# A change to a kernel

A Trainium2 kernel in raw Bass. Each change is traced through the code before it is run; then its result is given, and at the end why.

## The inputs

From the reference program:

~~~python
D_MODEL = 1024
BATCH = 1
SEQ = 256
DEPTH = 2
GRID_W = 64
CTX_LEN = 256
ROPE_BASE = 10000.0
EPS = 1e-6
N_MOD = 6
N_EVEN = (DEPTH + 1) // 2
N_ODD = DEPTH // 2
ATTN_BLK = 128
CONV_W = 4
CONV_PAD = (2, 1)
MLA_HEADS = 8
MLA_NOPE = 64
MLA_ROPE = 32
MLA_QK = MLA_NOPE + MLA_ROPE
MLA_V = 64
MLA_Q_RANK = 384
MLA_KV_RANK = 256
LRU_WIDTH = 512
LRU_BLOCKS = 8
LRU_BLOCK_DIM = LRU_WIDTH // LRU_BLOCKS
LRU_C = 8.0
AB_IN = MLA_Q_RANK + MLA_KV_RANK + MLA_ROPE + 2 * LRU_WIDTH
AB_OUT = MLA_HEADS * MLA_V + LRU_WIDTH
SWA_HEADS = 8
SWA_KV_HEADS = 2
SWA_HD = 64
WINDOW = 128
SSD_HEADS = 8
SSD_HD = 64
SSD_INNER = SSD_HEADS * SSD_HD
SSD_STATE = 128
SSD_GROUPS = 2
SSD_CHUNK = 128
SSD_CONV_DIM = SSD_INNER + 2 * SSD_GROUPS * SSD_STATE
CD_IN = SWA_HEADS * SWA_HD + 2 * SWA_KV_HEADS * SWA_HD + SSD_INNER + SSD_CONV_DIM + 2 * SSD_HEADS
CD_OUT = SWA_HEADS * SWA_HD + SSD_INNER
N_EXPERTS = 32
N_GROUPS = 4
EXPERTS_PER_GROUP = N_EXPERTS // N_GROUPS
TOP_K = 2
~~~

The reference program's inputs, by name, type and shape:

~~~text
x: float32 [1, 256, 1024]
c: float32 [1, 1024]
ctx: float32 [1, 256, 1024]
c_ctx: float32 [1024]
ada_w: float32 [2, 1024, 6144]
ada_b: float32 [2, 6144]
norm1_g: float32 [2, 1024]
norm2_g: float32 [2, 1024]
ab_w_in: float32 [1, 1024, 1696]
ab_w_out: float32 [1, 1024, 1024]
mla_q_norm_g: float32 [1, 384]
mla_w_q_up: float32 [1, 384, 768]
mla_kv_norm_g: float32 [1, 256]
mla_w_kv_up: float32 [1, 256, 1024]
mla_q_head_g: float32 [1, 96]
mla_k_head_g: float32 [1, 96]
lru_conv_w: float32 [1, 4, 512]
lru_conv_b: float32 [1, 512]
lru_w_a: float32 [1, 2, 8, 64, 64]
lru_b_a: float32 [1, 2, 512]
lru_w_x: float32 [1, 2, 8, 64, 64]
lru_b_x: float32 [1, 2, 512]
lru_lambda: float32 [1, 2, 512]
cd_w_in: float32 [1, 1024, 2320]
cd_w_out: float32 [1, 1024, 1024]
swa_q_head_g: float32 [1, 64]
swa_k_head_g: float32 [1, 64]
swa_sink: float32 [1, 8]
ssd_conv_w: float32 [1, 4, 1024]
ssd_conv_b: float32 [1, 1024]
ssd_a_log: float32 [1, 2, 8]
ssd_dt_bias: float32 [1, 2, 8]
ssd_d: float32 [1, 2, 8]
ssd_norm_g: float32 [1, 512]
router_w: float32 [1024, 32]
router_b: float32 [32]
moe_w_gate: float32 [2, 32, 1024, 512]
moe_w_up: float32 [2, 32, 1024, 512]
moe_w_down: float32 [2, 32, 512, 1024]
~~~

## The kernel

This version passes the check below. Parts that the changes do not touch are left out, as marked.

~~~python
import numpy as np
from contextlib import ExitStack
import concourse.bass as bass
from concourse import mybir
F32 = mybir.dt.float32
I32 = mybir.dt.int32
U32 = mybir.dt.uint32
ALU = mybir.AluOpType
ACT = mybir.ActivationFunctionType
AX = mybir.AxisListType
P = 128
D = 1024
KC = D // P
# ... lines 14 to 19 left out
BANK = 512
QR, KVR, RP = 384, 256, 32
NH, NOPE, QK, VD = 8, 64, 96, 64
# ... lines 23 to 27 left out
NE, NG, EPG, TOPK, DE = 32, 4, 8, 2, 512
MB = 32
# ... lines 30 to 33 left out
class Chain:
    def __init__(self, engine, sem):
        self.engine, self.sem, self.n = engine, sem, 0
    def step(self, ins):
        self.n += 1
        ins.then_inc(self.sem, 1)
        self.engine.wait_ge(self.sem, self.n)
    def go(self, ins):
        self.n += 1
        ins.then_inc(self.sem, 1)
    def wait(self):
        self.engine.wait_ge(self.sem, self.n)
def cut(region, offset, *dims):
    n = int(np.prod(dims))
    flat = region[:, offset:offset + n]
    if len(dims) == 1:
        return flat
    names = "abcd"[:len(dims)]
    spec = f"p ({' '.join(names)}) -> p {' '.join(names)}"
    return flat.rearrange(spec, **{k: v for k, v in zip(names[1:], dims[1:])})
class Core:
    def __init__(self, nc, ctx, ins, outs):
        self.nc, self.ctx, self.i, self.o = nc, ctx, ins, outs
        self.n_sem, self.stage_sems = 0, []
        def sb(name, n, dt=F32, rows=P):
            return ctx.enter_context(nc.sbuf_tensor("sb_" + name, [rows, n], dt))
        self.ring = [sb("ring0", 12288), sb("ring1", 12288)]
        self.x_flat = sb("x", NT * D)
        self.h_flat = sb("h", NT * D)
        self.ht_flat = sb("ht", NT * D)
        self.scr = sb("scratch", 15360)
        self.x = cut(self.x_flat, 0, NT, D)
        self.h = cut(self.h_flat, 0, NT, D)
        self.ht = cut(self.ht_flat, 0, KC, T)
        self.ident = sb("ident", P)
        self.cols_ab = sb("cols_ab", 49)
        self.cols_cd = sb("cols_cd", 44)
        self.stat = sb("stat", 184)
        self.bound = sb("bound", 2 * NE + 2, I32, 1)
        self.slot = sb("slot", 2 * NT, U32)
        self.wsel = sb("wsel", 2 * NT)
        self.ps = [ctx.enter_context(nc.psum_tensor(f"bank{b}", [P, BANK], F32)) for b in range(8)]
        self.mod = nc.dram_tensor("mod", [2, 2 * NMOD * D], F32).ap()
        self.sorted_out = nc.dram_tensor("sorted_out", [(MAXB[0] + 1) * MB, D], F32).ap()
        self.act_chain = Chain(nc.scalar, self.sem("act_chain"))
        self.dve_chain = Chain(nc.vector, self.sem("dve_chain"))
        self.pool_chain = Chain(nc.gpsimd, self.sem("pool_chain"))
        self.stage_sems = []
    def sem(self, name):
        self.n_sem += 1
        handle = self.nc.alloc_semaphore(name=f"{name}_{self.n_sem}")
        self.stage_sems.append(handle)
        return handle
    def done_semaphores(self, keep):
        done = [x for x in self.stage_sems if x not in keep]
        self.stage_sems = list(keep)
        return done
    def bank(self, b, *dims):
        return cut(self.ps[b], 0, *dims)
    def hold_clock(self, out, n):
        width = out.shape[1] // P
        for _ in range(n):
            self.nc.tensor.matmul(out.rearrange("p (a f) -> p a f", f=P), self.ident[:],
                                  self.ident[:].unsqueeze(1).to_broadcast([P, width, P]), start=True, stop=True, skip_group_check=True)
class Modulation:
    CH = NMOD * D // BANK
    Q = P // 32
    def __init__(self, c, segments, ring, tables, condk):
        self.c, self.segments = c, segments
        self.chunks = [(layer, ch) for layer, lo, hi in segments for ch in range(lo, hi)]
        self.n = len(self.chunks)
        self.ring = [cut(r, at, KC, BANK) for r, at in ring]
        self.scales = [a for a, (_, ch) in enumerate(self.chunks) if ch // 2 % 3 == 1]
        self.bias = tables[:, 0:self.n * P]
        self.gain = tables[:, self.n * P:(self.n + len(self.scales)) * P]
        self.n_loads = self.Q * (len(segments) + len(self.scales) // 2)
        self.condk = cut(condk, 0, KC, 32)
        self.silu = cut(c.stat, 160, 2, KC)
    def preset_tables(self, done):
        self.c.nc.gpsimd.memset(self.bias, 0.0).then_inc(done, 1)
        self.c.nc.gpsimd.memset(self.gain, 1.0).then_inc(done, 1)
    def spread_columns(self, done):
        step, v = self.c.dve_chain.step, self.c.nc.vector
        step(v.memset(self.condk[:, :, :], 0.0))
        for s in range(2):
            step(v.tensor_copy(self.condk[:, :, s], self.silu[:, s, :]))
        self.c.nc.vector.sem_inc(done, 1)
    def load_weights(self, engine, a, done):
# ... lines 122 to 127 stand in the diff
        i, Q = self.c.i, self.Q
        for q in range(Q):
            at = 0
            for layer, lo, hi in self.segments:
                src = i["ada_b"][layer].rearrange("(ch q n) -> q ch n", q=Q, n=P)[q]
                engine.dma_start(self.rows_of(self.bias, q, at, at + hi - lo), src[lo:hi].partition_broadcast(2)).then_inc(done, 16)
                at += hi - lo
            for pair in range(len(self.scales) // 2):
                layer, ch = self.chunks[self.scales[2 * pair]]
                src = i[f"norm{ch // 6 + 1}_g"][layer].rearrange("(ch q n) -> q ch n", q=Q, n=P)[q]
                engine.dma_start(self.rows_of(self.gain, q, 2 * pair, 2 * pair + 2), src.partition_broadcast(2)).then_inc(done, 16)
    def product(self, a, bank, part=0):
        w = self.ring[a % len(self.ring)]
        for k in range(KC):
            for q in range(self.Q):
                last = self.c.nc.tensor.matmul(self.c.ps[bank][32 * q:32 * q + 32, part * P:part * P + P], self.condk[:, k, :], w[:, k, q * P:(q + 1) * P],
                                               start=k == 0, stop=k == KC - 1)
        return last
    def finish(self, a, bank, done, part=0):
        v = self.c.nc.vector
        row = self.bias[:, a * P:(a + 1) * P]
        last = v.tensor_tensor(row, self.c.ps[bank][:, part * P:part * P + P], row, ALU.add)
        if a in self.scales:
            self.c.dve_chain.step(last)
            g = self.scales.index(a)
            last = v.scalar_tensor_tensor(row, row, 1.0, self.gain[:, g * P:(g + 1) * P], ALU.add, ALU.mult)
        last.then_inc(done, 1)
    def store(self, engine, done):
        for q in range(self.Q):
            at = 0
            for layer, lo, hi in self.segments:
                dst = self.c.mod[:, layer * NMOD * D:(layer + 1) * NMOD * D].rearrange("s (ch q n) -> q s ch n", q=self.Q, n=P)[q]
                engine.dma_start(dst[:, lo:hi], self.rows_of(self.bias, q, at, at + hi - lo)).then_inc(done, 16)
                at += hi - lo
def first_stage(c, md, first_chunk, other_chunks):
    nc, i = c.nc, c.i
    cond_in, cond_ready, columns = c.sem("cond_in"), c.sem("cond_ready"), c.sem("cond_columns")
    loaded, rows_t = c.sem("setup_loaded"), c.sem("rows_transposed")
    ab, cd = c.ring[1][0:49, 0:P], c.ring[1][0:44 + 3 * KC, P:2 * P]
    vectors = [(ab[0:16, :], i["lru_conv_w"].rearrange("a w (m p) -> (a w m) p", p=P)),
               (ab[16:20, :], i["lru_conv_b"].rearrange("a (m p) -> (a m) p", p=P)),
               (ab[20:28, :], i["lru_b_a"].rearrange("a d (m p) -> (a d m) p", p=P)),
               (ab[28:36, :], i["lru_b_x"].rearrange("a d (m p) -> (a d m) p", p=P)),
               (ab[36:44, :], i["lru_lambda"].rearrange("a d (m p) -> (a d m) p", p=P)),
               (ab[44:47, :], i["mla_q_norm_g"].rearrange("a (m p) -> (a m) p", p=P)),
               (ab[47:49, :], i["mla_kv_norm_g"].rearrange("a (m p) -> (a m) p", p=P)),
               (cd[0:32, :], i["ssd_conv_w"].rearrange("a w (m p) -> (a w m) p", p=P)),
               (cd[32:40, :], i["ssd_conv_b"].rearrange("a (m p) -> (a m) p", p=P)),
               (cd[40:44, :], i["ssd_norm_g"].rearrange("a (m p) -> (a m) p", p=P)),
               (cd[44:44 + 2 * KC, :], i["ada_b"][0, 0:2 * D].rearrange("(m p) -> m p", p=P)),
               (cd[44 + 2 * KC:44 + 3 * KC, :], i["norm1_g"][0].rearrange("(m p) -> m p", p=P))]
    modcol, norm_cols = cut(c.scr, 12288, 2, 2, KC), c.scr[:, 12320:12320 + 3 * KC]
    shift_b, scale_b, gain = (norm_cols[:, j * KC:(j + 1) * KC] for j in range(3))
    streams = [(c.ident[:], i["ident"]), (c.x[:, 0:LT, :], i["x"].rearrange("b (t p) d -> p (b t) d", p=P)),
               (c.x[:, LT:NT, :], i["ctx"].rearrange("b (t p) d -> p (b t) d", p=P))]
    n_setup = 16 * (len(vectors) + len(streams))
    w_in = [c.sem(f"ada_w_in{a}") for a in range(md.n)]
    cond = cut(c.ht_flat, 0, 2, KC)
    product, rows_out, rows_turned, shift_ready, scale_ready = (
        c.sem(x) for x in ("ada_product", "ada_rows_copied", "ada_rows_turned", "shift_columns", "scale_columns"))
    rows_copied = c.sem("columns_copied")
    W = LT * P
    ss, eps = c.stat[:, 0:NT], c.stat[:, NT:NT + 1]
    rows = cut(c.ring[0], 0, md.n, P)
    eps_set, means, roots, scaled, turned = (c.sem(x) for x in ("eps_set", "square_means", "roots_ready", "rows_scaled", "x_turned"))
    ORDER = (3, 0, 1, 2)
    def turned_count(s, b):
        return b + 1 if s == 0 else 4 + ORDER.index(b) + 1
    def row_part(a):
        return c.ps[a % 2][:, a // 2 * P:(a // 2 + 1) * P]
    def turned_rows(slot):
        return c.ps[2][:, slot * 2 * P:(slot + 1) * 2 * P].rearrange("p (k r) -> p k r", k=KC)[:, :, 0:2]
    def columns_of(slot):
        return modcol[:, :, slot, :].rearrange("p s k -> p k s")
    def both(col):
        return col.unsqueeze(2).to_broadcast([P, KC, 2])
    with nc.Block() as block:
        @block.sync
        def _(sp):
# ... lines 207 to 213 stand in the diff
        @block.scalar
        def _(act):
            for dst, src in streams + vectors:
                act.dma_start(dst, src).then_inc(loaded, 16)
            act.wait_ge(cond_in, 32)
            nc.scalar.activation(md.silu[:, :, :], cond[:, :, :], ACT.Silu).then_inc(cond_ready, 1)
            act.wait_ge(eps_set, 1)
            nc.scalar.activation(c.stat[:, NT + 1:NT + 2], eps, ACT.Sqrt)
            act.wait_ge(loaded, n_setup)
            for s in range(2):
                for t in range(s * LT, (s + 1) * LT):
                    nc.scalar.activation(c.h[:, t, :], c.x[:, t, :], ACT.Square, scale=D ** -0.5, accum_out=ss[:, t:t + 1]).then_inc(means, 1)
                act.wait_ge(means, (s + 1) * LT)
                of_stream = ss[:, s * LT:(s + 1) * LT]
                nc.scalar.activation(of_stream, of_stream, ACT.Sqrt, bias=eps).then_inc(roots, 1)
            act.wait_ge(shift_ready, 1)
            act.wait_ge(scale_ready, 2)
            for s in range(2):
                for b in (0, 2):
                    act.wait_ge(turned, turned_count(s, b))
                    for k in (2 * b, 2 * b + 1):
                        nc.scalar.activation(c.ht[:, k, s * W:(s + 1) * W], c.bank(4 * (1 - s) + b, 2, W)[:, k % 2, :], ACT.Identity,
                                             bias=modcol[:, s, 0, k:k + 1], scale=modcol[:, s, 1, k:k + 1])
# ... lines 237 to 244 stand in the diff
                                 skip_group_check=True).then_inc(rows_turned, 1)
            def turn(s, b):
                for t in range(s * LT, (s + 1) * LT):
                    pe.wait_ge(scaled, t + 1)
                    for k in (2 * b, 2 * b + 1):
                        last = nc.tensor.transpose(c.bank(4 * (1 - s) + b, 2, LT, P)[:, k % 2, t % LT, :], c.h[:, t, k * P:(k + 1) * P], c.ident[:])
                last.then_inc(turned, 1)
            pe.wait_ge(columns, 1)
            product_of(0)
            product_of(1)
            pe.wait_ge(loaded, n_setup)
            nc.tensor.transpose(c.ps[7][:, 0:49], ab, c.ident[0:49, 0:49])
            nc.tensor.transpose(c.ps[7][:, 64:108 + 3 * KC], cd, c.ident[0:44 + 3 * KC, 0:44 + 3 * KC]).then_inc(rows_t, 1)
            turn_rows(0)
            turn_rows(1)
            pe.wait_ge(rows_copied, 3)
            for b in range(4):
# ... lines 262 to 272 stand in the diff
            turn(1, 2)
        @block.vector
        def _(dve):
            step, v = c.dve_chain.step, nc.vector
            v.memset(eps, EPS).then_inc(eps_set, 1)
# ... lines 278 to 284 stand in the diff
            dve.wait_ge(rows_t, 1)
            v.tensor_copy(c.cols_ab[:], c.ps[7][:, 0:49]).then_inc(rows_copied, 1)
            v.tensor_copy(c.cols_cd[:], c.ps[7][:, 64:108]).then_inc(rows_copied, 1)
            v.tensor_copy(norm_cols, c.ps[7][:, 108:108 + 3 * KC]).then_inc(rows_copied, 1)
            dve.wait_ge(rows_copied, 3)
            step(v.tensor_scalar(scale_b, scale_b, 1.0, None, ALU.add))
            for s in range(2):
                of_stream = ss[:, s * LT:(s + 1) * LT]
                dve.wait_ge(roots, s + 1)
                step(v.reciprocal(of_stream, of_stream))
                for t in range(s * LT, (s + 1) * LT):
                    v.tensor_scalar(c.h[:, t, :], c.x[:, t, :], ss[:, t:t + 1], None, ALU.mult).then_inc(scaled, 1)
            dve.wait_ge(rows_turned, 2)
            v.tensor_tensor(columns_of(0), turned_rows(0), both(shift_b), ALU.add).then_inc(shift_ready, 1)
            copy_rows(2)
            copy_rows(3)
            dve.wait_ge(rows_turned, 4)
            v.tensor_tensor(columns_of(1), turned_rows(1), both(scale_b), ALU.add).then_inc(scale_ready, 1)
            dve.wait_ge(scale_ready, 1)
            v.tensor_tensor(columns_of(1), columns_of(1), both(gain), ALU.mult).then_inc(scale_ready, 1)
            dve.wait_ge(scale_ready, 2)
            for s in range(2):
                for b in ((1, 3), (3, 1))[s]:
                    dve.wait_ge(turned, turned_count(s, b))
                    for k in (2 * b, 2 * b + 1):
                        v.tensor_scalar(c.ht[:, k, s * W:(s + 1) * W], c.bank(4 * (1 - s) + b, 2, W)[:, k % 2, :],
                                        modcol[:, s, 1, k:k + 1], modcol[:, s, 0, k:k + 1], ALU.mult, ALU.add)
def mod_row(c, stream, layer, slot, n=1):
    at = (layer * NMOD + slot) * D
    return c.mod[stream, at:at + n * D].partition_broadcast(P)
def load_chunk(c, sp, w_dram, w_in, chunk_of, ch):
    c0, n = chunk_of[ch]
    sp.dma_start(cut(c.ring[1], (ch % 3) * KC * BANK, KC, n),
                 w_dram.rearrange("o (k p) n -> p (o k) n", k=KC)[:, :, c0:c0 + n]).then_inc(w_in[ch % 3], 16)
def softplus_head(c, x, e):
    nc, step = c.nc, c.dve_chain.step
    step(nc.vector.tensor_scalar(e, x, -1.0, None, ALU.mult))
    step(nc.vector.tensor_tensor(e, e, x, ALU.min))
def softplus_tail(c, x, e, s, m):
    nc, step = c.nc, c.dve_chain.step
    step(nc.vector.tensor_scalar(s, e, 2.0, None, ALU.add))
    step(nc.vector.reciprocal(s, s))
    step(nc.vector.tensor_tensor(e, e, s, ALU.mult))
    step(nc.vector.tensor_tensor(s, e, e, ALU.mult))
    step(nc.vector.tensor_scalar(m, s, 1.0 / 17, 1.0 / 15, ALU.mult, ALU.add))
    for q in (13, 11, 9, 7, 5, 3, 1):
        step(nc.vector.tensor_tensor(m, m, s, ALU.mult))
        step(nc.vector.tensor_scalar(m, m, 1.0 / q, None, ALU.add))
    step(nc.vector.tensor_tensor(m, m, e, ALU.mult))
    step(nc.vector.tensor_scalar(x, x, 0.0, None, ALU.max))
    step(nc.vector.scalar_tensor_tensor(x, m, 2.0, x, ALU.mult, ALU.add))
def row_bcast(ap, n=P):
    return ap[0].partition_broadcast(n)
def conv_channels(c, dst, src, m, w_cols, b_col, width, streams=2):
    nc, step = c.nc, c.dve_chain.step
    out, src = dst[:, m, :].rearrange("p (s t) -> p s t", s=2)[:, 0:streams], src[:, m, 0:streams]
    step(nc.vector.tensor_scalar(out, src[:, :, 0:SEQ], w_cols[0], b_col, ALU.mult, ALU.add))
    for w in range(1, width):
        step(nc.vector.scalar_tensor_tensor(out, src[:, :, w:w + SEQ], w_cols[w], out, ALU.mult, ALU.add))
def zero_pads(c, padded, chunks):
    for j in range(chunks):
        c.pool_chain.step(c.nc.gpsimd.memset(padded[:, j, :, 0:2], 0.0))
        c.pool_chain.step(c.nc.gpsimd.memset(padded[:, j, :, SEQ + 2:SEQ + 4], 0.0))
def rope_with_gain(c, w, turns, t, t1, t2, heads, f):
    nc, step = c.nc, c.dve_chain.step
    v = w.rearrange("p h (a two f) -> p h a two f", a=2, two=2)
    x1, x2 = v[:, :, :, 0, :], v[:, :, :, 1, :]
    (cos1, sin1), (cos2, sin2) = ([turns[:, two, cs * LT + t].unsqueeze(1).to_broadcast([P, heads, 2, f]) for cs in range(2)] for two in range(2))
    step(nc.vector.tensor_tensor(t1, x1, sin1, ALU.mult))
    step(nc.vector.tensor_tensor(t2, x2, sin2, ALU.mult))
    step(nc.vector.tensor_tensor(x1, x1, cos1, ALU.mult))
    step(nc.vector.tensor_tensor(x2, x2, cos2, ALU.mult))
    step(nc.vector.tensor_tensor(x1, x1, t2, ALU.subtract))
    step(nc.vector.tensor_tensor(x2, x2, t1, ALU.add))
def rope(c, w, cos, sin, t1, t2, heads, f):
    nc, step = c.nc, c.dve_chain.step
    v = w.rearrange("p h (a two f) -> p h a two f", a=2, two=2)
    x1, x2 = v[:, :, :, 0, :], v[:, :, :, 1, :]
    cb = cos.unsqueeze(1).to_broadcast([P, heads, 2, f])
    sb = sin.unsqueeze(1).to_broadcast([P, heads, 2, f])
# ... lines 365 to 370 left out
class MixerAB:
    def __init__(self, c):
# ... lines 373 to 388 left out
        self.sp = [c.scr[:, 15272 + 8 * j:15280 + 8 * j] for j in range(3)]
        self.qt = cut(c.ht_flat, 0, NH, T)
        self.wo = cut(c.ring[1], 0, KC, D)
        self.v = cut(c.ring[1], 10240, NT, NH * VD)
        self.junk = [c.ring[1][:, 8192 + t * (KVR + RP):8192 + (t + 1) * (KVR + RP)] for t in range(NT)]
        self.xc, a0, gi0, th0, b0, self.hs = (cut(c.ring[0], 2048 * j, 4, T) for j in range(6))
# ... lines 395 to 398 left out
        self.sq = [c.ring[1][:, 8704 + j * NH * QK:8704 + (j + 1) * NH * QK] for j in range(2)]
# ... lines 400 to 403 left out
def project_lru_stage(c, m, w_in, md, ada_in):
    nc, i = c.nc, c.i
    S = c.sem
# ... lines 407 to 413 left out
    zeros, cleared, parts = S("zeros_ready"), S("spare_blocks_cleared"), range(NE * MB, c.sorted_out.shape[0], P)
    product, out_a, out_v = S("proj_product"), S("proj_copied_act"), S("proj_copied_dve")
# ... lines 416 to 422 left out
        S(x) for x in ("log_a_ready", "tanh_ready", "a_ready", "root_in_ready", "root_ready", "lru_gate_gelu"))
    def copied(engine, u):
        if u in by_vector:
            engine.wait_ge(out_v, u - by_vector[0] + 1)
        else:
            engine.wait_ge(out_a, u + 1 if u < by_vector[0] else u + 1 - len(by_vector))
# ... lines 429 to 432 left out
    with nc.Block() as block:
        @block.sync
        def _(sp):
# ... lines 436 to 441 left out
            sp.wait_ge(product, 4)
            load_chunk(c, sp, i["ab_w_in"], w_in, CHUNKS_AB, 3)
            sp.wait_ge(cleared, 16 * len(parts))
            sp.dma_start(m.wq, i["mla_w_q_up"].rearrange("o (k p) n -> p (o k) n", p=P)).then_inc(up_in, 16)
            sp.dma_start(m.wkv, i["mla_w_kv_up"].rearrange("o (k p) n -> p (o k) n", p=P)).then_inc(up_in, 16)
            sp.wait_ge(product, 8)
            md.load_weights(sp, 0, ada_in[0])
            sp.wait_ge(scaled_in, 1)
            md.load_weights(sp, 1, ada_in[1])
        @block.gpsimd
        def _(pool):
# ... lines 453 to 457 left out
            for r in parts:
                n = min(P, rows - r)
                pool.dma_start(c.sorted_out[r:r + n, :], none[0:n, :]).then_inc(cleared, 16)
            pool.wait_ge(cleared, 16 * len(parts))
        @block.tensor
        def _(pe):
            def project(u):
                ch, idx, _ = units[u]
                if idx == 0:
                    pe.wait_ge(w_in[ch % 3], 16 * (ch // 3 + 1))
# ... lines 468 to 471 left out
                w = cut(c.ring[1], (ch % 3) * KC * BANK, KC, CHUNKS_AB[ch][1])
                for k in range(KC):
                    if ch % 2:
# ... lines 475 to 478 left out
                last.then_inc(product, 1)
# ... lines 480 to 501 left out
        def _(act):
            def copy_out(u):
                act.wait_ge(product, u + 1)
# ... lines 505 to 549 left out
        def _(dve):
            step, go, v = c.dve_chain.step, c.dve_chain.go, nc.vector
            def copy_out(u):
                dve.wait_ge(product, u + 1)
# ... lines 554 to 616 left out
def mla_stage(c, m, md, ada_in, used, next_chunks):
    nc, i = c.nc, c.i
    S = c.sem
    lat_mean, lat_root, lat_norm, lat_turned, cq_t, ckv_t = (
        S(x) for x in ("latent_mean", "latent_root", "latent_normed", "latent_turned", "cq_turned_copied", "ckv_turned_copied"))
    up_squared, gains_set = S("up_squared"), S("gain_columns_set")
    up, up_out, mean_r, root_r, head_ready, head_turned, head_copied = (
        S(x) for x in ("up_product", "up_copied", "head_mean", "head_root", "head_ready", "head_turned", "head_t_copied"))
    query_turned = S("query_latent_turned")
    small_in, preset, tables_in, columns = S("mla_small_in"), S("mod_tables_preset"), S("mod_tables_in"), S("cond_columns")
    R = len(md.ring)
# ... lines 628 to 642 left out
    with nc.Block() as block:
        @block.sync
        def _(sp):
# ... lines 646 to 652 left out
            for a in range(2, md.n):
                if a >= R:
                    sp.wait_ge(ada_product, a - R + 1)
                md.load_weights(sp, a, ada_in[a % R])
# ... lines 657 to 669 left out
        def _(pe):
# ... lines 671 to 683 left out
            def project(n):
# ... lines 685 to 688 left out
                for q, b in enumerate(up_banks(n)):
# ... lines 690 to 693 left out
                    else:
                        for k in range(KVR // P):
                            last = nc.tensor.matmul(c.ps[b][:], m.ckvt[:, k, t * P:(t + 1) * P],
                                                    m.wkv[:, k, q * BANK:(q + 1) * BANK], start=k == 0, stop=k == KVR // P - 1)
# ... lines 698 to 700 left out
            c.hold_clock(c.ps[0][:], 1)
# ... lines 702 to 711 left out
            for n in range(N):
                for a in ada_chunks(n):
# ... lines 714 to 716 left out
                    md.product(a, 2 + a % 2).then_inc(ada_product, 1)
# ... lines 718 to 726 left out
        def _(act):
# ... lines 728 to 732 left out
            def copy_up(n):
# ... lines 734 to 739 left out
                parts = [c.bank(b, 4, QK if n < NT else NOPE + VD) for b in up_banks(n)]
                for q in range(2):
                    nc.scalar.activation(squares(n)[:, 4 * q:4 * q + 4, :], parts[q][:, :, 0:width], ACT.Square).then_inc(up_squared, 1)
                for q in range(2):
                    nc.scalar.activation(rows[n % 2][:, 4 * q:4 * q + 4, 0:width], parts[q][:, :, 0:width], ACT.Copy).then_inc(up_out, 1)
                if n >= NT:
                    for q in range(2):
                        nc.scalar.activation(m.v[:, t, q * 4 * VD:(q + 1) * 4 * VD].rearrange("p (h f) -> p h f", h=4),
                                             parts[q][:, :, NOPE:], ACT.Copy).then_inc(up_out, 1)
# ... lines 749 to 822 left out
    def store_rows(sp):
        md.store(sp, stored)
        sp.wait_ge(stored, 16 * md.Q * len(md.segments))
    return store_rows
def attention_stage(c, units, qt, kt, v_of, scale, dst_t, p, pt, width, sink=None, mask=None, sp_work=None, sp_end=None, md=None, out=None, store_rows=None, ada_in=None):
# ... lines 828 to 830 left out
    scored, masked, nmax_r, exp_r, p_ready, turned, pt_ready, product, out_r = (
# ... lines 832 to 845 left out
    with nc.Block() as block:
        @block.sync
        def _(sp):
# ... lines 849 to 852 left out
            if md:
                R = len(md.ring)
                sp.wait_ge(ada_product, 1)
                md.load_weights(sp, R, ada_in[0])
            if sp_work:
                sp_work(sp)
            if md:
                for a in range(R + 1, md.n):
                    sp.wait_ge(ada_product, a - R + 1)
                    md.load_weights(sp, a, ada_in[a % R])
# ... lines 863 to 866 left out
                sp.wait_ge(stored, 16 * md.Q * len(md.segments))
# ... lines 868 to 874 left out
        def _(pe):
# ... lines 876 to 888 left out
            def values(j):
# ... lines 890 to 897 left out
                last.then_inc(product, 1)
            score(0)
            score(1)
            for j in range(pairs):
# ... lines 902 to 904 left out
                if j in out_after:
# ... lines 906 to 913 left out
                    out.product(u, 7, out.ahead_steps).then_inc(out_product, 1)
                for part, a in enumerate(ada_after.get(j, ())):
# ... lines 916 to 921 left out
                    pe.wait_ge(ada_in[a % len(md.ring)], 16 * (a // len(md.ring) + 1))
                    md.product(a, 7, part).then_inc(ada_product, 1)
                for u in (2 * j, 2 * j + 1):
                    if mask and j < min(out_after):
                        c.hold_clock(c.ps[7][:], 1)
# ... lines 927 to 931 left out
        def _(act):
# ... lines 933 to 944 left out
            for u in range(n):
                act.wait_ge(turned, u + 1)
                if u >= 4:
                    act.wait_ge(product, u // 2 - 1)
# ... lines 949 to 953 left out
        def _(dve):
# ... lines 955 to 973 left out
            def copy_out(j):
                h, t, _ = units[2 * j]
                dve.wait_ge(product, j + 1)
# ... lines 977 to 1012 left out
class Output:
    def __init__(self, c, layer, tiles, after, ahead_steps, wo, halves, gates_at, tmps_at, wo_in):
        self.c, self.layer, self.wo, self.halves, self.wo_in = c, layer, wo, halves, wo_in
        self.units = [(t, q) for t in tiles for q in range(2)]
        self.after, self.ahead_steps = after, ahead_steps
# ... lines 1018 to 1023 left out
        self.tmps = [c.scr[:, at:at + BANK] for at in tmps_at]
    def load_gates(self, engine):
        for s in self.streams:
            engine.dma_start(self.gates[s], mod_row(self.c, s, self.layer, 2)).then_inc(self.gate_in, 16)
    def product(self, u, bank, steps):
        t, q = self.units[u]
        for k in steps:
            src = self.halves[k // 4][:, k % 4, t * P:(t + 1) * P]
            last = self.c.nc.tensor.matmul(self.c.ps[bank][:], src, self.wo[:, k, q * BANK:(q + 1) * BANK], start=k == steps[0], stop=k == steps[-1])
        return last
    def add(self, u, bank, tmp):
        (t, q), c, v = self.units[u], self.c, self.c.nc.vector
        cols = slice(q * BANK, (q + 1) * BANK)
        c.dve_chain.step(v.tensor_tensor(tmp, c.ps[bank][:], self.gates[t // LT][:, cols], ALU.mult))
        return v.tensor_tensor(c.x[:, t, cols], c.x[:, t, cols], tmp, ALU.add)
class MoE:
    def __init__(self, c, layer):
        self.layer = layer
        self.nt = nt = NT if layer == 0 else LT
# ... lines 1043 to 1049 left out
        slots = (c.ring[0], c.ring[1], c.scr[:, 3072:])
# ... lines 1051 to 1055 left out
        self.before = cut(c.scr, 320, 2, P)
# ... lines 1057 to 1083 left out
        self.summed = layer == 1
# ... lines 1085 to 1103 left out
        self.spare_down = {RING + a: (place, c.sem(f"spare_down_in{a}")) for a, place in enumerate(places[:1 + layer])}
        self.semaphores += [done for _, done in self.spare_down.values()]
        self.pair = cut(c.scr, 4096, NT, 2, D)
        self.gate = cut(c.scr, 0, 2, D)
def output_front_stage(c, m, tiles, out, sp_work):
    nc, nt = c.nc, m.nt
    S = c.sem
    product, taken = S("out_product"), S("out_added")
    cols_in, eps_set, means, roots, scaled, turned, ht_ready, ht_odd, h_ready = (
        S(x) for x in ("mod_columns_in", "eps_set", "square_means", "roots_ready", "rows_scaled", "x_turned", "ht_ready", "ht_odd", "h_ready"))
    part_logits, part_copied, logits, scored, chosen, ranked, stacked = (
        S(x) for x in ("part_logits", "part_copied", "router_logits", "router_scores", "experts_chosen", "ranks", "ident_stacked"))
# ... lines 1116 to 1128 left out
    with nc.Block() as block:
        @block.sync
        def _(sp):
            at = (m.layer * NMOD + 3) * D
# ... lines 1133 to 1135 left out
            if m.summed:
                for q in range(CB):
                    at = (m.layer * NMOD + 5) * D + q * (D // CB)
                    sp.dma_start(m.gate_rows[MB * q:MB * q + MB, :], c.mod[0, at:at + D // CB].partition_broadcast(MB)).then_inc(m.gate_in, 16)
            sp_work(sp)
            sp.wait_ge(product, left)
            load_gate_up(c, m, sp, 1, 1)
            sp.wait_ge(taken, left)
            if m.layer == 0:
# ... lines 1145 to 1151 left out
        def _(act):
# ... lines 1153 to 1158 left out
            def evict(s, banks):
                for b in banks:
# ... lines 1161 to 1178 left out
        def _(pe):
# ... lines 1180 to 1201 left out
            for n, (t, q) in enumerate(out.left):
                out.product(out.first + n, (n + 1) % 4, out.left_steps).then_inc(product, 1)
# ... lines 1204 to 1213 left out
            c.hold_clock(c.ps[3][:], 1 if last_stream else 2)
            turn(last_tile)
            pe.wait_ge(taken, left)
            c.hold_clock(c.ps[3][:], 1)
# ... lines 1218 to 1224 left out
            if m.summed:
                for t in tiles:
                    for half in range(2):
                        nc.tensor.matmul(m.sum_banks[t][half][:], c.ident[:], c.x[:, t, half * BANK:(half + 1) * BANK], start=True, stop=False,
                                         skip_group_check=True)
            else:
                pe.wait_ge(scored, 1)
                c.hold_clock(c.ps[7][:], 6)
# ... lines 1233 to 1246 left out
            c.hold_clock(spare, 1 if m.summed else 2)
# ... lines 1248 to 1250 left out
            c.hold_clock(spare, 2 if m.summed else 1)
            pe.wait_ge(placed, 1)
            nc.tensor.matmul(places, m.before[0:NE, 1, :], m.sums[0:NE, :, :], start=True, stop=True).then_inc(sums_ready, 1)
            c.hold_clock(c.ps[0][:] if m.summed else spare, 2)
        @block.vector
        def _(dve):
# ... lines 1257 to 1286 left out
            def add(n):
                dve.wait_ge(product, n + 1)
# ... lines 1289 to 1383 left out
            else:
                step(v.tensor_copy(c.slot[:].rearrange("p (k t) -> p k t", k=TOPK)[:, :, 0:nt], m.cur))
def load_matrix(c, m, sp, e, j, name):
    at = slice(e, e + 1) if isinstance(e, int) else bass.ds(e, 1)
    if name == "moe_w_down":
        dst, src, done = m.down[j], c.i[name].rearrange("l e (p k) n -> l p e (k n)", k=DE // P), m.down_in[j]
    else:
        dst, src, done = m.gu[j][:, int(name == "moe_w_up")], c.i[name].rearrange("l e (p k) n -> l p e (k n)", k=KC), m.gu_in[j]
    sp.dma_start(dst.rearrange("p k n -> p (k n)"), src[m.layer][:, at, :].rearrange("p e n -> p (e n)")).then_inc(done, 16)
def load_half(c, m, sp, e, j, name, half, done):
    at = slice(e, e + 1) if isinstance(e, int) else bass.ds(e, 1)
    dst, k = (m.down[j], DE // P) if name == "moe_w_down" else (m.gu[j][:, int(name == "moe_w_up")], KC)
    n = dst.shape[2]
    src = c.i[name].rearrange("l e (p k) n -> l p e (k n)", k=k)[m.layer][:, at, half * k // 2 * n:(half + 1) * k // 2 * n]
    sp.dma_start(dst[:, half * k // 2:(half + 1) * k // 2, :].rearrange("p k n -> p (k n)"), src.rearrange("p e n -> p (e n)")).then_inc(done, 16)
def load_gate_up_half(c, m, sp, e, j, half, done):
    load_half(c, m, sp, e, j, "moe_w_gate", half, done)
    load_half(c, m, sp, e, j, "moe_w_up", half, done)
def load_spare_down(c, m, sp, e):
    src = c.i["moe_w_down"].rearrange("l e (p k) n -> l e p (k n)", k=DE // P)[m.layer, e]
    place, done = m.spare_down[e]
    for half in range(2):
# ... lines 1406 to 1410 left out
        sp.dma_start(dst, src[:, lo * D:hi * D]).then_inc(done, 16)
# ... lines 1412 to 1417 left out
def load_rows(c, m, sp):
    for s in range(m.nt // LT):
        sp.dma_start(m.rows[s].rearrange("p a b -> p (a b)"), mod_row(c, s, m.layer, 3, 2)).then_inc(m.rows_in, 16)
# ... lines 1421 to 1425 left out
def experts_stage(c, m, used=()):
    nc, nt = c.nc, m.nt
    S = c.sem
    gathered, xt_ready, gu_first, gu_product, silu_r, hm_ready, hmt_ready, y_product, y_copied = (
        S(x) for x in ("rows_gathered", "rows_turned", "gate_up_first_half", "gate_up_product", "silu_ready", "hidden_ready", "hidden_turned",
                       "down_product", "block_out_copied"))
# ... lines 1432 to 1435 left out
    last_block = MAXB[m.layer]
    FQ, DQ = DE // CB, D // CB
    ROUNDS = NE // RING
    def bound(engine, e, low, high):
        at = slice(e, e + 1) if isinstance(e, int) else bass.ds(e, 1)
        return engine.value_load(c.bound[0:1, at], min_val=low, max_val=high)
    def total(engine):
        return bound(engine, NE, NE, last_block)
    with nc.Block() as block:
# ... lines 1445 to 1578 left out
        def _(dve):
# ... lines 1580 to 1587 left out
            def turn_rows():
                v.transpose(m.xt, c.bank(0, MB, KC).rearrange("p j k -> p k j")).then_inc(xt_ready, 1)
            pick(0)
            dve.wait_ge(gathered, 1)
            turn_rows()
            pick(1)
            with dve.Fori(0, total(dve)) as b:
# ... lines 1595 to 1599 left out
                turn_rows()
                pick(b + 2)
def experts_sum_stage(c, m, out):
    nc, nt = c.nc, m.nt
    S = c.sem
    gathered, xt_ready, gu_first, gu_product, silu_r, hm_ready, hmt_ready, y_product = (
        S(x) for x in ("rows_gathered", "rows_turned", "gate_up_first_half", "gate_up_product", "silu_ready", "hidden_ready", "hidden_turned", "down_product"))
# ... lines 1607 to 1611 left out
    last_block = MAXB[m.layer]
    FQ, DQ = DE // CB, D // CB
    ROUNDS = NE // RING
    def bound(engine, e, low, high):
        at = slice(e, e + 1) if isinstance(e, int) else bass.ds(e, 1)
        return engine.value_load(c.bound[0:1, at], min_val=low, max_val=high)
    def total(engine):
        return bound(engine, NE, NE, last_block)
    with nc.Block() as block:
# ... lines 1621 to 1668 left out
        def _(pe):
# ... lines 1670 to 1675 left out
            def add_block(n, stop):
                pe.wait_ge(spread_ready, n)
                pe.wait_ge(gated, n)
                for turn in range(2):
                    if turn:
                        pe.wait_ge(half_added, n)
                    for q in range(CB):
                        t = (q + turn) % 2
                        last = nc.tensor.matmul(m.sum_banks[t][q // 2][:, q % 2 * DQ:(q % 2 + 1) * DQ], m.spread[MB * q:MB * q + MB, t * P:(t + 1) * P],
                                                m.gated[MB * q:MB * q + MB, :], start=False, stop=stop and turn == 1, skip_group_check=True)
# ... lines 1686 to 1745 left out
        def _(act):
# ... lines 1747 to 1752 left out
            for t in range(nt):
                nc.scalar.activation(c.x[:, t, BANK:D], m.sum_banks[t][1][:], ACT.Copy).then_inc(copied[t], 1)
        @block.vector
        def _(dve):
# ... lines 1757 to 1765 left out
            def turn_rows():
                v.transpose(m.xt, c.bank(0, MB, KC).rearrange("p j k -> p k j")).then_inc(xt_ready, 1)
# ... lines 1768 to 1775 left out
            turn_rows()
# ... lines 1777 to 1785 left out
            with dve.Fori(0, n) as b:
# ... lines 1787 to 1791 left out
                turn_rows()
# ... lines 1793 to 1798 left out
            for t in range(nt):
                v.tensor_copy(c.x[:, t, 0:BANK], m.sum_banks[t][0][:]).then_inc(copied[t], 1)
# ... lines 1801 to 1804 left out
class MixerCD:
    def __init__(self, c):
# ... lines 1807 to 1815 left out
        self.y, self.sq = (cut(c.ring[1], at, 4, SEQ) for at in (9216, 10240))
        self.root = c.ring[1][:, 11264:11264 + SEQ]
# ... lines 1818 to 1829 left out
        self.sp = [cut(c.scr, o + 128 + 64 * j, NT, 2 * SH) for j in range(3)]
        self.far = cut(c.scr, o + 320, LT, P)
        self.u = cut(c.h_flat, 0, 8, T)
        self.xs = cut(c.ring[0], 0, NT, SI)
        self.xdt = cut(c.ring[0], 2048, 2, NT, SI)
        self.cb = cut(c.ring[0], 6144, 2, 2, NT, SEQ)
        places = ((c.ring[0], 10240), (c.ring[0], 11264), (c.scr, 12480), (c.ring[1], 8192), (c.scr, 3200), (c.scr, 4224))
        self.e = [cut(r, at, NT, SEQ) for r, at in places]
        self.diagonal = [cut(r, at, 2, SEQ + P)[:, :, 0:P] for r, at in places]
        self.wo = cut(c.ring[1], 0, KC, D)
        self.p = cut(c.ring[1], 8192, 4, T)
        self.pt = cut(c.ring[1], 10240, 4, 4, P)
        self.attn_t = cut(c.ht_flat, 0, 4, SEQ)
        self.work = c.ring[0][:, 6144:6144 + LT * SI]
def load_cd_chunk(c, sp, w_in, ch):
    n = sum(cols for _, cols in CHUNKS_CD[ch])
    w = cut(c.ring[1], (ch % 3) * KC * BANK, KC, n)
    src, at = c.i["cd_w_in"].rearrange("o (p k) n -> p (o k) n", k=KC), 0
    for c0, cols in CHUNKS_CD[ch]:
        sp.dma_start(w[:, :, at:at + cols], src[:, :, c0:c0 + cols]).then_inc(w_in[ch % 3], 16)
        at += cols
def combine_project_ssd_stage(c, mo, m, prefetch, w_in, used):
    nc, i = c.nc, c.i
    S = c.sem
# ... lines 1854 to 1861 left out
        S(x) for x in ("mod_columns_in", "eps_set", "square_means", "roots_ready", "rows_scaled", "x_turned", "ht_even", "ht_odd"))
# ... lines 1863 to 1865 left out
    product, out_v, out_a, pads = S("proj_product"), S("proj_copied_dve"), S("proj_copied_act"), S("pads_zeroed")
    conv_r, u_ready, dt_e, dt_exp, a_exp, a_ready = S("conv_ready"), S("u_ready"), S("dt_ready"), S("dt_exp"), S("a_exp"), S("a_ready")
    xs_turned, xs_copied, cum_r, gram, gram_out, row_r, e_in, e_exp, m_ready, y_part, y_done = (
        S(x) for x in ("xs_turned", "xs_copied", "cumulated", "cb_product", "cb_masked", "row_broadcast", "exponent_ready", "decay_ready",
                       "mixer_ready", "pair_done", "y_done"))
# ... lines 1871 to 1874 left out
        S(x) for x in ("head_mean", "head_root", "head_ready", "head_turned", "head_t_copied", "queries_copied"))
# ... lines 1876 to 1897 left out
    def done(u):
        return TILE_ORDER.index(u) + 1 if u < XBC else u + 1
    def copied(engine, u):
        if u < QUERY:
            engine.wait_ge(out_v, 2 * u + 2)
        elif u < XBC:
            engine.wait_ge(q_out, u - QUERY + 1)
        else:
            engine.wait_ge(out_a, u - XBC + 1)
    with nc.Block() as block:
        @block.sync
        def _(sp):
            for s in streams:
                sp.dma_start(mo.gate[:, s, :], mod_row(c, s, mo.layer, 5)).then_inc(gate_in, 16)
            row = (mo.layer + 1) * NMOD * D
# ... lines 1913 to 1926 left out
            sp.wait_ge(product, done(QUERY - 1))
            load_cd_chunk(c, sp, w_in, 3)
            sp.wait_ge(product, XBC)
            load_cd_chunk(c, sp, w_in, 4)
            sp.wait_ge(side, SMALL)
        @block.gpsimd
        def _(pool):
            for t in tiles:
                for k in range(TOPK):
                    pool.indirect_dma_start(mo.pair[:, t, k, :], None, c.sorted_out,
                                            bass.IndirectOffsetOnAxis(ap=c.slot[:, k * NT + t:k * NT + t + 1], axis=0)
# ... lines 1938 to 1945 left out
        def _(pe):
            def project(u):
                ch, idx = units[u]
                if u == 0 or units[u - 1][0] != ch:
                    pe.wait_ge(w_in[ch % 3], weights_in[ch])
                w = cut(c.ring[1], (ch % 3) * KC * BANK, KC, sum(cols for _, cols in CHUNKS_CD[ch]))
                for k in range(KC):
                    if ch in (2, 3):
                        lhs, rhs = w[:, k, idx % 4 * P:(idx % 4 + 1) * P], c.ht[:, k, 0:wide(idx) * SEQ]
                    elif ch == 4:
# ... lines 1956 to 1959 left out
                last.then_inc(product, 1)
# ... lines 1961 to 2004 left out
            def turn_heads(b):
# ... lines 2006 to 2008 left out
                for slot, (rows, _) in enumerate(batches[b]):
                    last = nc.tensor.transpose(c.bank(5, 4, P)[0:HD, slot, :], rows, c.ident[:])
# ... lines 2011 to 2024 left out
            c.hold_clock(c.ps[0][:], 5)
            turn_x(0)
            c.hold_clock(c.ps[0][:], 2)
# ... lines 2028 to 2083 left out
            c.hold_clock(c.ps[0][:], 5)
        @block.scalar
        def _(act):
# ... lines 2087 to 2134 left out
            for t in range(LT):
                act.wait_ge(product, done(QUERY + t))
                nc.scalar.activation(m.q[:, t, :], c.ps[bank_of(QUERY + t)][:], ACT.Copy).then_inc(q_out, 1)
            for j in range(8):
                n = wide(j)
                act.wait_ge(product, XBC + j + 1)
# ... lines 2141 to 2160 left out
            for j in range(4):
                act.wait_ge(product, GATE + j + 1)
# ... lines 2163 to 2173 left out
        def _(dve):
# ... lines 2175 to 2212 left out
            for u in range(NT):
                dve.wait_ge(product, done(u))
# ... lines 2215 to 2323 left out
def program(nc, ins, outs):
    with ExitStack() as ctx:
        c = Core(nc, ctx, ins, outs)
        first = Modulation(c, [(0, 0, 4)], [(c.scr, j * KC * BANK) for j in range(3)] + [(c.ring[0], KC * BANK)],
                           c.ring[0][:, 0:1024], c.ring[0][:, 1024:2048])
        late = Modulation(c, [(0, 4, Modulation.CH), (1, 0, 2)], [(c.ring[1], KC * BANK)] + [(c.ring[0], j * KC * BANK) for j in (1, 0, 2)],
                          c.ring[1][:, 0:3584], c.ring[1][:, 3584:KC * BANK])
        last = Modulation(c, [(1, 2, Modulation.CH)], [(c.ring[0], j * KC * BANK) for j in (0, 2, 1)],
                          c.ring[1][:, 8192:9984], c.ring[1][:, 9984:10240])
# ... lines 2333 to 2335 left out
        w_in = [c.sem(f"ab_w_in{j}") for j in range(3)]
        def first_chunk(sp):
            load_chunk(c, sp, ins["ab_w_in"], w_in, CHUNKS_AB, 0)
        def other_chunks(sp):
            for ch in (1, 2):
                load_chunk(c, sp, ins["ab_w_in"], w_in, CHUNKS_AB, ch)
        first_stage(c, first, first_chunk, other_chunks)
        late_in = [c.sem(f"late_ada_w_in{j}") for j in range(len(late.ring))]
        project_lru_stage(c, m, w_in, late, late_in)
        used = c.done_semaphores([*mo.semaphores, *late_in])
        last_in = [c.sem(f"last_ada_w_in{j}") for j in range(3)]
        store_rows = mla_stage(c, m, late, late_in, used, [lambda sp, a=a: last.load_weights(sp, a, last_in[a]) for a in range(3)])
# ... lines 2348 to 2350 left out
        after = {NH // 2 * (u // 2 + 1) + 2 + u % 2: u for u in range(2 * (NT - 1))}
# ... lines 2352 to 2361 left out
        w_in = [c.sem(f"cd_w_in{j}") for j in range(3)]
        def first_chunks(sp):
            for ch in range(3):
                load_cd_chunk(c, sp, w_in, ch)
        done_moe, mo = mo, MoE(c, 1)
        m = MixerCD(c)
        combine_project_ssd_stage(c, done_moe, m, first_chunks, w_in, c.done_semaphores([*w_in, *mo.semaphores]))
# ... lines 2369 to 2385 left out
INPUTS = ["x", "c", "ctx", "c_ctx", "ada_w", "ada_b", "norm1_g", "norm2_g", "ab_w_in", "ab_w_out", "mla_q_norm_g",
# ... lines 2387 to 2421 left out
~~~

## The check

Each version is built for the chip and then run in the instruction-level simulator with its race detector on. The run must end, and the outputs must be finite and agree with the reference within bounds. A version can fail by a data race, a semaphore race, a deadlock, NaN or inf, wrong values, a read of memory that it has not written, or a refusal by the build. The simulator fills memory that was never written with NaN and refuses most reads of bytes that still belong to an earlier tile.

## Change 1, to the kernel above

~~~diff
--- before.py
+++ after.py
@@ -122,6 +122,23 @@
         layer, ch = self.chunks[a]
         w = self.c.i["ada_w"].rearrange("l (p k) m -> p l k m", k=KC)[:, layer]
         engine.dma_start(self.ring[a % len(self.ring)], w[:, :, ch * BANK:(ch + 1) * BANK]).then_inc(done, 16)
+    def load_half_slot(self, engine, a, done):
+        layer, ch = self.chunks[a]
+        slot, half = ch // 2, a % 2
+        w = self.c.i["ada_w"].rearrange("l (p k) m -> p l k m", k=KC)[:, layer]
+        engine.dma_start(self.half_slot(a), w[:, half * KC // 2:(half + 1) * KC // 2, slot * D:(slot + 1) * D]).then_inc(done, 16)
+    def half_slot(self, a):
+        return self.ring[a % len(self.ring)].rearrange("p k n -> p (k n)").rearrange("p (k n) -> p k n", k=KC // 2)
+    def half_product(self, a, banks, parts):
+        w, half = self.half_slot(a), a % 2
+        for j in range(2):
+            for i in range(KC // 2):
+                for q in range(self.Q):
+                    at = j * BANK + q * P
+                    last = self.c.nc.tensor.matmul(self.c.ps[banks[j]][32 * q:32 * q + 32, parts[j] * P:parts[j] * P + P],
+                                                   self.condk[:, half * KC // 2 + i, :], w[:, i, at:at + P],
+                                                   start=half == 0 and i == 0, stop=half == 1 and i == KC // 2 - 1, skip_group_check=True)
+        return last
     def rows_of(self, table, q, first, end):
         return table[32 * q:32 * q + 2, first * P:end * P].rearrange("s (ch n) -> s ch n", n=P)
     def load_tables(self, engine, done):
@@ -207,7 +224,7 @@
             sp.dma_start(cond[:, 0, :], i["c"].rearrange("b (p k) -> p (b k)", k=KC)).then_inc(cond_in, 16)
             sp.dma_start(cond[:, 1, :], i["c_ctx"].rearrange("(p k) -> p k", k=KC)).then_inc(cond_in, 16)
             for a in range(md.n):
-                md.load_weights(sp, a, w_in[a])
+                md.load_half_slot(sp, a, w_in[a])
             sp.wait_ge(rows_t, 1)
             first_chunk(sp)
             other_chunks(sp)
@@ -237,8 +254,9 @@
         @block.tensor
         def _(pe):
             def product_of(a):
+                slot = a // 2
                 pe.wait_ge(w_in[a], 16)
-                md.product(a, a % 2, a // 2).then_inc(product, 1)
+                md.half_product(a, (0, 1), (slot, slot)).then_inc(product, 1)
             def turn_rows(a):
                 pe.wait_ge(rows_out, a + 1)
                 nc.tensor.matmul(c.ps[2][:, a * P:(a + 1) * P], rows[:, a, :], c.ident[:], start=True, stop=True,
@@ -262,11 +280,11 @@
                 turn(0, b)
             product_of(2)
             turn(1, 3)
+            c.hold_clock(c.ps[2][:, 2 * P:4 * P], 5)
+            product_of(3)
             turn_rows(2)
-            c.hold_clock(c.ps[1][:, 2 * P:4 * P], 5)
-            product_of(3)
+            turn_rows(3)
             turn(1, 0)
-            turn_rows(3)
             turn(1, 1)
             pe.wait_ge(shift_ready, 1)
             pe.wait_ge(scale_ready, 2)
@@ -278,7 +296,7 @@
             dve.wait_ge(cond_ready, 1)
             md.spread_columns(columns)
             def copy_rows(a):
-                dve.wait_ge(product, a + 1)
+                dve.wait_ge(product, a // 2 * 2 + 2)
                 v.tensor_copy(rows[:, a, :], row_part(a)).then_inc(rows_out, 1)
             copy_rows(0)
             copy_rows(1)
~~~

### Trace

1. The hunks in order.
 - Hunk 1 adds `load_half_slot`, `half_slot` and `half_product`. They use the four first-stage ring slots, `condk`, and PSUM banks given by `banks[j]` with parts `parts[j]`.
 - Hunk 2 makes the SP queue load with `md.load_half_slot(sp, a, w_in[a])`. The count stays at one DMA and 16 per semaphore.
 - Hunk 3 makes `product_of(a)` call `md.half_product(a, (0, 1), (slot, slot))`, with one `product` increment. It now writes banks 0 and 1 for every a.
 - Hunk 4 reorders PE. After `turn(1, 3)` comes a `hold_clock` on `c.ps[2][:, 2 * P:4 * P]` (it was on ps[1]), then `product_of(3)`, `turn_rows(2)`, `turn_rows(3)`, `turn(1, 0)`, `turn(1, 1)`.
 - Hunk 5 makes `copy_rows(a)` wait `product` for `a // 2 * 2 + 2`, that is 2, 2, 4, 4.

2. Shapes of the loads. The first `Modulation` has chunks (0,0) to (0,3), so n = 4, and the ring has 4 entries. Is the half slot the right size? A ring entry is `cut(r, at, KC, BANK)`, 8 x 512 = 4096 elements. `half_slot` views it as 4 x 1024 = 4096 contiguous elements. The source is k in 0:4 or 4:8 by columns slot*1024 to slot*1024+1024, so [128, 4, 1024] on both sides. The entries are scr 0, 4096 and 8192 (ending at 12288, where `modcol` begins) and ring0 4096 to 8192. `rows` takes ring0 0:512. The footprint is unchanged and nothing new overlaps.

3. Do the products compute the old values? In the old form, chunk a was bank a%2, part a//2, with weight columns a*512 + q*128. In the new form, with slot s and bank j, the columns are s*1024 + j*512 + q*128, which is chunk 2s+j. `row_part(2s+j)` reads bank j, part s, so the two agree. The contraction for a = 0 uses `condk` k 0..3 with w[:, 0..3]. For a = 1 it uses k = 4 + i, loaded from rows 4:8. All eight k are covered once.

4. Accumulation bits. Does any start matmul clear them between the two halves?
 - `product_of(0)` starts each quadrant q of banks 0 and 1 at i = 0. `product_of(1)` follows immediately with start False, so it adds.
 - `product_of(2)` starts part 1 in banks 0 and 1. That clears bits over bank x quadrant, but part 0 is complete and data is not cleared.
 - Before `product_of(3)` come `turn(1, 3)`, which uses bank 4*(1-1)+3 = 3, and the hold, now in bank 2. Neither touches bank 0 or 1. On ps[1] the hold would have cleared part 1's bits. The sums come out right.
 - Four quadrants each have their own start, and the Trainium skill's PSUM page makes the zero region the bank x the quadrants written. The quadrants do not disturb each other.

5. Do reads of banks 0 and 1 meet the new writes? `copy_rows(0)` and `copy_rows(1)` wait `product` 2, after both halves. PE then transposes into bank 7. `turn_rows(0)` and `turn_rows(1)` wait `rows_out` 1 and 2, so both copies are complete before `product_of(2)` writes banks 0 and 1. `copy_rows(2)` and `copy_rows(3)` wait 4, after `product_of(3)`. PE then needs `rows_out` 3 and 4 before `turn(1, 0)` overwrites bank 0 and `turn(1, 1)` bank 1. Closed by the waits in `turn_rows`.

6. Deadlock. Is there a cycle in the new order? PE reaches `product_of(3)` after `turn(1, 3)`, which needs `scaled` 4. DVE issues all four scaled rows before its wait for `rows_turned` 2, which PE gave early. `product_of(3)` needs only `w_in[3]` = 16. `copy_rows(2)` then sees 4, and `turn_rows(2)` and `turn_rows(3)` follow. `rows_turned` reaches 4, then `scale_ready` 1 and 2. The turn order for s = 1 is still 3, 0, 1, 2, matching `ORDER`. No cycle.

7. The moved hold. The writes are five start=True matmuls into bank 2, columns 256:512, all four quadrants. `turn_rows(2)` writes columns 256:384 and `turn_rows(3)` writes 384:512, both later in PE order and with start=True. The values survive.

8. Who else uses bank 2 at that time? DVE runs `v.tensor_tensor(columns_of(0), turned_rows(0), both(shift_b), ALU.add)`, and `turned_rows(0)` is `c.ps[2][:, 0:256]`, in all partitions. It waits only for `rows_turned` 2. PE's last wait before the hold is `scaled` = 4, inside `turn(1, 3)` at t = 3. Is the read ordered before the hold?
 - The fourth `scaled` increment comes from the DVE instruction before this read, so `scaled` = 4 says nothing about the read.
 - The read's own increment is `shift_ready`, and PE waits for it only after `turn(1, 1)`.
 - The reverse direction is open too, since `rows_turned` 2 predates the hold.
 No edge exists either way.

9. Was this protected before the change? The first bank 2 write after `turn_rows(1)` was `turn_rows(2)`, behind `rows_out` 3. That increment comes from `copy_rows(2)`, issued by DVE after the read, on an engine with a strict FIFO. The old hold sat in bank 1, whose reader `copy_rows(1)` had been waited for. The change puts the hold ahead of the `rows_out` 3 wait and moves it into the bank being read.

10. Does it matter that the columns are disjoint (0:256 against 256:512)? The Trainium skill's PSUM page says that a TensorE write and a VectorE read on one bank x quadrant collide whatever the addresses, with the rule to guard by bank. The instructions can be close in time. After `scaled` 4, DVE goes straight to the small read, while PE does two transposes, k = 6 and 7 of tile 3, and then the hold. The read may well finish first in a typical timing, but nothing enforces it. A detector working on ordering would report it; one that only sees actual overlap or byte ranges could miss it.

11. Other bank 2 users. `turn(1, 2)` writes all of bank 2 after `shift_ready` 1 and `scale_ready` 2, so both DVE reads of it are complete. ACT's read of bank 2 waits for the `turned` count. Only the hold is exposed.

12. Weighing. The arithmetic, the bit handling, the counts and the progress of the engines all close. The one fault is the unordered pair in bank 2: PE's `hold_clock` write against DVE's read of `turned_rows(0)`. It leaves the values right, so the expected first report is a PSUM bank conflict under the race check. The doubt is that the byte ranges are disjoint and the read is likely over before the hold begins.

Verdict before the run: it fails with a data race (chance of passing: 33 in 100).

### Result

The version failed with a data race.

~~~text
PsumBankConflict: PSUM bank conflict (core 0): PE WRITE(bank2) and the earlier DVE READ(bank2) both use PSUM bank 2, partitions 0-31, and nothing orders them: the earlier instruction is DVE instruction #17 and engine PE is only synchronized with DVE instructions through #16.
Prior Instruction I-341 : DVE TensorTensor wait:S[ada_rows_turned_32]>=2 out=[dt.float32@sb_scratch_set+12288:[[15360, 128], [1, 8], [16, 2]]] in=[dt.float32@bank2_set:[[512, 128], [32, 8], [1, 2]], dt.float32@sb_scratch_set+12320:[[15360, 128], [1, 8], [0, 2]]] op=AluOpType.add  update:S[shift_columns_33]++1
Current Instruction I-246 :  PE Matmult out=[dt.float32@bank2_set+256:[[512, 128], [1, 256]]] in=[dt.float32@sb_ident_set:[[128, 128], [0, 2], [1, 128]], dt.float32@sb_ident_set:[[128, 128], [1, 128]]] start_tensor_calc=True stop_tensor_calc=True tile_size=(128, 128) tile_position=(0, 0) 
~~~

## Trying a fix

Step 8 already found this pair: I-246 is the `hold_clock` matmul on `c.ps[2][:, 2 * P:4 * P]`, I-341 the read of `turned_rows(0)`. PE has synchronized through DVE #16; the read is #17. PE needs its `shift_ready` increment before the hold; banks 0 and 1 hold open sums.

~~~diff
--- before.py
+++ after.py
@@ -281,4 +281,5 @@
             product_of(2)
             turn(1, 3)
+            pe.wait_ge(shift_ready, 1)
             c.hold_clock(c.ps[2][:, 2 * P:4 * P], 5)
             product_of(3)
~~~

The new wait counts the read's own increment, so the read is complete before the first hold writes bank 2. DVE can reach it: all eight `scaled` rows need only ACT's `roots`, and `rows_turned` 2 came earlier from PE, so no cycle forms. The next DVE read of bank 2 waits for `rows_turned` 4, which follows the hold in PE order. The remaining risk is a second fault in the half products that the first report hid. Chance of passing: 90 in 100.

The patched version passed the check.

The run passed, and the patch cures the fault: the wait counts the read's own increment. It was not run on a chip. The hold and `product_of(3)` give up the freedom to run ahead of that read. "all eight `scaled` rows need only ACT's `roots`" is wrong: there are four (`NT`), and before them DVE also waits for `product` 2, `rows_t` 1 and `rows_copied` 3, all reachable.

## Why change 1 failed

The rule comes from the message and the Trainium skill's PSUM page: accesses by two engines to one bank and quadrant need an order, even at disjoint columns. Before the change, bank 2 was next written by `turn_rows(2)`, behind `rows_out` 3, which `copy_rows(2)` gives after the read.

On a chip an overlap would raise `PSUM_COLLISION` and could give the read wrong data; whether the two overlap in time is not run.

The trace in hindsight. The forecast was right. Steps 8 and 9 decided it, and they hold: `scaled` 4 precedes the read, and the hold had moved ahead of the `rows_out` 3 wait. Step 10 left open, as a guess about the detector, whether disjoint columns or a read likely finished would hide the pair; the message settles that the checker goes by bank, partitions and ordering. Step 12's "It leaves the values right" is not assured on a chip, where an overlap could give the read wrong data. Step 4's remark that a hold on bank 1 between the two halves would clear part 1's bits explains why the patched version keeps the hold in bank 2 and adds a wait.

To carry over. When a matmul, even one that only holds the clock, moves to another place or PSUM bank, list every read and write by another engine in the quadrants of that bank that it writes, and find the wait that orders each one before or after it at the new position; disjoint columns do not help.
